# A change to a kernel

A Trainium2 kernel in raw Bass. Each change is traced through the code before it is run; then its result is given, and at the end why.

## The inputs

From the reference program:

~~~python
D_MODEL = 1024
BATCH = 1
SEQ = 256
DEPTH = 2
HEAD_DIM = 64
NSA_HEADS = 4
DIFF_HEADS = 4
FOX_HEADS = 8
NSA_WIDTH = NSA_HEADS * HEAD_DIM
DIFF_WIDTH = DIFF_HEADS * HEAD_DIM
FOX_WIDTH = FOX_HEADS * HEAD_DIM
MIX_WIDTH = NSA_WIDTH + DIFF_WIDTH + FOX_WIDTH
NSA_KV_HEADS = 1
NSA_GROUP = NSA_HEADS // NSA_KV_HEADS
NSA_BRANCHES = 3
CMP_BLOCK = 32
CMP_STRIDE = 16
CMP_HIDDEN = 256
SLC_BLOCK = 64
SLC_TOPK = 16
WINDOW = 512
DIFF_QK_DIM = HEAD_DIM // 2
DIFF_V_DIM = HEAD_DIM
D_FF = 2752
PLE_DIM = 256
ROPE_THETA = 10000.0
QUERY_BLOCK = 128
SLC_QUERY_BLOCK = 32
LN_EPS = 1e-5
NEG_BIG = -1e30
DEEPNORM_ALPHA = (2.0 * DEPTH) ** 0.25
DEEPNORM_BETA = (8.0 * DEPTH) ** -0.25
IN_SPLITS = (
    NSA_WIDTH,
    6 * NSA_KV_HEADS * HEAD_DIM,
    NSA_BRANCHES * NSA_HEADS,
    2 * DIFF_HEADS * DIFF_QK_DIM,
    2 * DIFF_HEADS * DIFF_QK_DIM,
    DIFF_HEADS * DIFF_V_DIM,
    FOX_WIDTH, FOX_WIDTH, FOX_WIDTH,
    FOX_HEADS,
)
IN_COLS = sum(IN_SPLITS)
N_MOD = 9
def setup_inputs(seed=0):
    out = dict(first_inputs(seed))
    for name, value in second_inputs(seed + 1).items():
        if name != "x":
            out[name + "_2"] = value
    return out
def setup_inputs(seed=0):
    import zlib
    import numpy as np
    out = dict(_drawn_inputs(seed))
    spreads = {}
    factors = {'fox_b_f': 51.448,
     'nsa_pos_k': 200.0,
     'nsa_pos_v': 200.0,
     'nsa_phi_k1': 28.798,
     'nsa_phi_k2': 28.361,
     'diff_lambda': 5.678,
     'diff_subln_g': 176.418,
     'ple_b_gate': 22.853,
     'conv_pw1_b_2': 8.0,
     'conv_dw_b_2': 6.09,
     'conv_ln_g_2': 3.005,
     'conv_ln_b_2': 8.0,
     'conv_pw2_b_2': 5.129,
     'attn_sink_2': 8.0,
     'nsa_phi_v1': 3.256,
     'nsa_phi_v2': 2.95}
    for name, (base, spread) in spreads.items():
        noise = np.random.default_rng([zlib.crc32(name.encode()), seed]).standard_normal(out[name].shape)
        drawn = base * np.exp(spread * noise) if base else spread * noise
        out[name] = __import__('jax').numpy.asarray(drawn.astype(out[name].dtype))
    for name, factor in factors.items():
        out[name] = (out[name] * factor).astype(out[name].dtype)
    return out
~~~

## The kernel

This version passes the check below. Parts that the changes do not touch are left out, as marked.

~~~python
import math
from contextlib import ExitStack
import numpy as np
import concourse.bass as bass
from concourse import mybir
P = 128
D = 1024
KT = D // P
S = 256
ST = S // P
DEPTH = 2
FF = 2816
FT = FF // P
Q = 512
RING = 11
STEPS = 11
LOOPS = FT // STEPS
AHEAD = 8
GROUPS = 18
NEG = -1e30
ALPHA = (2.0 * DEPTH) ** 0.25
CMP_BLOCK, CMP_STRIDE = 32, 16
# ... lines 23 to 31 stand in the diff
F32 = mybir.dt.float32
F32R = mybir.dt.float32r
# ... lines 34 to 49 left out
    at, place = 0, {}
# ... lines 51 to 57 left out
    def put(name, a, rows=slice(0, P)):
# ... lines 59 to 87 left out
    seen = (ends[None, None, :] <= np.arange(S).reshape(ST, P).T[:, :, None])
# ... lines 89 to 115 left out
def by_k(w):
    return w.reshape(-1, P, w.shape[1]).transpose(1, 0, 2)
def stream():
# ... lines 119 to 128 left out
    fills = [("ada", l, g, 8, True) for l in range(DEPTH) for g in range(GROUPS)][::-1]
    for l in range(DEPTH):
# ... lines 131 to 133 left out
        yield from (("tile", ("w_in", l), t, 2, t == T_FORGET) for t in range(2, 18))
        yield from (("values", ("w_v", l), t, 4, False) for t in range(3))
        yield ("tile", ("w_v", l), 6, 2, False)
# ... lines 137 to 143 stand in the diff
        yield fills.pop()
        yield ("ple_proj", l, 0, 4, True)
        yield ("tile", ("ple", l), 0, 8, False)
        yield from (("tile", ("ple", l), t, 2, False) for t in range(4, KT))
# ... lines 148 to 161 stand in the diff
            yield from tiles(("pw2", 0), KT)
            yield fills.pop()
        else:
            yield ("tile", ("qk", 0), 0, 4, False)
            yield from (("tile", ("qk", 0), t, 2, False) for t in range(2, 10))
# ... lines 167 to 172 stand in the diff
def raw_quarters():
    return [raw for _, _, _, n, raw in stream() for _ in range(n)]
def lay_weights(inp):
    def matrix(key):
        kind, l = key
        if kind == "w_in":
# ... lines 179 to 182 left out
            last = np.zeros((D, P), np.float32)
# ... lines 184 to 201 left out
    def gate_up(key):
        kind, l = key
        if kind in ("ffn1", "ffn2"):
            out = []
            for n in ("gate", "up"):
                w = np.zeros((D, FF), np.float32)
                a = inp[f"{kind}_w_{n}"][l]
                w[:, :a.shape[1]] = a
                out.append(w)
            return out
        w = inp["conv_pw1_w_2"][0] if kind == "conv" else inp[f"{kind[:4]}_wi_2"][l]
        h = w.shape[1] // 2
        return [w[:, :h], w[:, h:]]
    def down(key):
        kind, l = key
        if kind in ("ffn1", "ffn2"):
# ... lines 218 to 225 left out
    at = 0
    held = {}
    def once(what, key, make):
        if held.get(what, (None,))[0] != key:
            held[what] = (key, make())
        return held[what][1]
    for kind, key, t, n, _ in items:
# ... lines 233 to 238 stand in the diff
        elif kind == "tile":
            w = once("tile", key, lambda: by_k(matrix(key)))
            parts = [w[:, 4 * a:4 * a + 4, i * P:i * P + P].reshape(P, -1) for a in range(2) for i in range(t, t + n // 2)]
        elif kind == "values":
            parts = [once("values", key, lambda: by_k(matrix(key)))[:, :, 2 * t * P:2 * t * P + 2 * P].reshape(P, -1)]
        elif kind == "ada":
            parts = [once("ada", key, lambda: by_k(inp["ada_w_2"][key]))[:, :, t * Q:t * Q + Q].reshape(P, -1)]
        elif kind == "phi":
            parts = [np.concatenate([inp[m][key].reshape(CMP_BLOCK, 64, HID).transpose(1, 0, 2)
                                     for m in ("nsa_phi_k1", "nsa_phi_v1")], axis=0).reshape(P, -1)]
        elif kind == "phi2":
            k2, v2 = by_k(inp["nsa_phi_k2"][key]), by_k(inp["nsa_phi_v2"][key])
            parts = [np.concatenate([k2, k2], axis=2).reshape(P, -1), np.zeros((P, Q - 2 * P), np.float32), v2.reshape(P, -1)]
        else:
            parts = [by_k(inp["ple_w_proj"][key]).reshape(P, -1)]
# ... lines 254 to 264 left out
        self.at = {}
    def __call__(self, sem, n=1):
        self.at[sem.name] = self.at.get(sem.name, 0) + n
        return self.at[sem.name]
    def now(self, sem):
        return self.at.get(sem.name, 0)
def build(nc, weights, consts, x_in, ctx_in, p_in, out, n_quarters):
    place, width = columns()
    RAW = raw_quarters()
    FILLS = DEPTH * GROUPS
    with ExitStack() as stack:
# ... lines 276 to 279 left out
        ps = stack.enter_context(nc.psum_tensor("ps", [P, 8, 512], F32))
        raw = sb("raw", [P, RING, Q])
        high = sb("high", [P, RING, Q])
        low = sb("low", [P, RING, Q])
# ... lines 284 to 290 left out
        gated = sb("gated", [P, 2, 512])
        std = sb("std", [P, 512])
        row_buf = sb("row_buf", [P, Q])
        mods_raw = sb("mods_raw", [P, NMOD, KT, 2])
# ... lines 295 to 336 left out
        tmp = gated
        square = hidden
        wide = hidden[:, KT:2 * KT, :]
# ... lines 340 to 345 stand in the diff
        def c(name, rows=slice(0, P)):
            s, w = place[name]
            return cst[rows, s:s + w]
        def r(ap):
            return ap.bitcast(F32R)
        landed = [sem(f"quarter_landed{i}") for i in range(RING)]
# ... lines 352 to 354 left out
        quarter_done = sem("quarter_done")
        high_ready = sem("high_ready")
        low_ready = sem("low_ready")
# ... lines 358 to 370 left out
        sig_ready = sem("sig_ready")
# ... lines 372 to 378 left out
        conv_taken = sem("conv_taken")
        side_product = sem("side_product")
        side_added = sem("side_added")
# ... lines 382 to 428 left out
        rows_taken = sem("rows_taken")
        rows_turned = sem("rows_turned")
        cols_taken = sem("cols_taken")
# ... lines 432 to 460 left out
            e.finish()
# ... lines 462 to 468 stand in the diff
            return ps[:, 4 + b, :].rearrange("p (t s) -> p t s", t=2)
        def halves(T):
# ... lines 471 to 500 left out
        JOBS = mixer_jobs()
# ... lines 502 to 534 left out
        class PE:
# ... lines 536 to 547 left out
            def mm(self, out, lhsT, rhs, first, last, **kw):
                return nc.tensor.matmul(out, lhsT, rhs, start=first, stop=last, **kw)
# ... lines 550 to 555 left out
            def quarter(self, lap=None):
                q, lo = self.q, self.split + 1
                assert not RAW[q]
                self.pe.wait_ge(low_ready, lo if lap is None else lap * (4 * STEPS) + lo)
# ... lines 560 to 562 left out
            def raw_quarter(self):
                q = self.q
                assert RAW[q]
                self.pe.wait_ge(landed[q % RING], 16 * (q // RING + 1))
                self.q += 1
# ... lines 568 to 575 stand in the diff
                        for n, (o, first) in enumerate(outs):
                            if i == 0:
                                quarters.append(self.quarter(lap))
                            if coming and n == 0:
                                self.pe.wait_ge(in_ready, coming[k])
                            h, lo = quarters[n]
                            w = (h[:, i * P:i * P + P], lo[:, i * P:i * P + P])
                            m = self.mm3(o, w, self.z(k, slice(0, T)), first and k == 0, k == KT - 1, skip_group_check=True)
                            if i == 3:
                                self.done(m)
            def tile(self, o, T, lap=None, coming=None):
                self.group([(o, True)], T, lap, coming)
            def gate_up(self, j, T):
                if T == 512:
                    return [(ps[:, 2 * (j % 4) + g, :], True) for g in range(2)]
                return [(ps[:, j % 4, g * S:g * S + S], g == 0) for g in range(2)]
# ... lines 592 to 648 left out
            def stats(self, T, bank, ready, per, src):
                for k in range(KT):
                    if k % 2 == 0:
# ... lines 652 to 669 stand in the diff
                    w = self.raw_quarter()
                    strip = slice(32 * (k % 4), 32 * (k % 4) + 32)
                    self.done(self.mm(ps[strip, rows, :], cs[:, k, :], w, k < 4, k >= 4))
                self.fills += 1
            def fills_out(self):
                if self.fills:
                    self.pe.wait_ge(rows_taken, self.fills)
                if self.turns:
                    self.pe.wait_ge(cols_taken, self.turns)
# ... lines 679 to 684 left out
            def pre_norm(self, T, n, l):
# ... lines 686 to 691 stand in the diff
                    for k in (6, 7):
                        self.stat(T, 0, sq_ready, square, k, False)
                if self.turns < fills_before(l, n):
                    self.turn_rows(3)
                assert self.turns >= fills_before(l, n)
            def ple(self, l):
# ... lines 698 to 706 left out
                coming = self.coming_input(S)
                self.fills_out()
                self.group([(ps[:, d, 0:S], True) for d in range(4)], S, coming=coming)
                for d in range(4, KT):
                    self.pe.wait_ge(sig_ready, self.seen.now(sig_ready) + d - 3)
# ... lines 712 to 716 left out
            def mixer(self, l):
# ... lines 718 to 783 left out
                self.mm(ps[:, 4, 0:NC], c("swap64"), kc[:], True, True).then_inc(kc_swapped, 1)
                pe.wait_ge(kc_ready, seen(kc_ready, 2))
                pe.wait_ge(val_ready, seen(val_ready, 1))
                for t in range(ST):
                    for h in (0, 2, 1, 3):
                        q = slice(64 * (h % 2), 64 * (h % 2) + 64)
# ... lines 790 to 801 stand in the diff
                m.then_inc(cmp_out, 1)
                pe.wait_ge(forget_low, seen(forget_low, 2))
# ... lines 804 to 810 stand in the diff
                    pair = (first, first + 1)
                    t = JOBS[first][0]
                    kw = (t + 1) * P
                    own = slice(t * P, t * P + P)
                    for m in range(2):
                        for n, (a, b) in enumerate(((zh, zh), (zl, zh), (zh, zl))):
                            for j in pair:
                                qt, kt, p0, wd, _, _ = JOBS[j][1][m]
                                rows = slice(p0, p0 + wd)
                                self.mm(ps[:, score_bank(j), m * S:m * S + kw], r(halves_at(a, qt)[rows, 0, own]), r(halves_at(b, kt)[rows, 0, 0:kw]),
                                        m == 0 and n == 0, False, skip_group_check=True)
                    for j in pair:
                        for m in range(2):
                            p0, wd, _, fh = JOBS[j][1][m][2:]
                            rows = slice(p0, p0 + wd)
# ... lines 826 to 828 left out
                    for j in pair:
                        both = ps[:, score_bank(j), :].rearrange("p (m k) -> p m k", m=2)[:, :, t * P:kw]
                        self.mm(both, r(ident_r[:]), r(low_r[:].unsqueeze(1).broadcast_to([P, 2, P])), False, True,
                                skip_group_check=True).then_inc(score_ready, 1)
                def blocks(j):
# ... lines 834 to 840 stand in the diff
                    h, lo = self.quarter()
                    for t in rows:
# ... lines 843 to 889 left out
            def conv(self):
                pe, seen = self.pe, self.seen
                coming = self.coming_input(512)
# ... lines 893 to 906 stand in the diff
            def attention(self):
                pe, seen = self.pe, self.seen
                self.fills_out()
# ... lines 910 to 912 left out
                pe.wait_ge(in_ready, seen.now(in_ready))
# ... lines 914 to 928 left out
                for n in range(4):
                    self.mm(ps[:, n, :], c("swapax"), q_at[:, 2 * n:2 * n + 2, :], True, True).then_inc(swapped, 1)
                self.mm(ps[:, 4, :], c("swapax"), k_at[:, :, 0:S], True, True).then_inc(swapped, 1)
# ... lines 932 to 937 left out
                def scores(first):
                    pair = (first, first + 1)
                    for n, (a, b) in enumerate(((zh, zh), (zl, zh), (zh, zl))):
                        for j in pair:
                            t, p, g, i = JOBS2[j]
                            rows = slice(64 * i, 64 * i + 64)
# ... lines 944 to 946 left out
                    for j in pair:
                        t = JOBS2[j][0]
                        self.mm(ps[:, score_bank(j), P:2 * P] if t == 0 else ps[:, score_bank(j), 0:P], r(ident_r[:]), r((low_r if t == 0 else high_r)[:]),
                                False, True, skip_group_check=True).then_inc(score_ready, 1)
                def v_of(j, kb, v):
# ... lines 952 to 958 stand in the diff
                    self.stat(S, 0, sq_ready, square, k, False)
        @block.tensor
        def _(pe):
            stages(PE(pe))
        class Act:
# ... lines 964 to 971 left out
            def f(self, out, in_, func, **kw):
                return nc.scalar.activation(out, in_, func, **kw)
            def start(self):
                self.act.wait_ge(x_landed, 16)
            def high(self, lap=None):
                q, act = self.s, self.act
                self.s += 1
                if q >= len(RAW) or RAW[q]:
                    return
                self.n += 1
                at = 16 * (q // RING + 1)
                act.wait_ge(landed[q % RING], at if lap is None else lap * (16 * 4) + at)
                at = q - RING + 1 + RING
                act.wait_ge(quarter_done, at if lap is None else lap * (4 * STEPS) + at)
                self.f(r(high[:, q % RING, :]), raw[:, q % RING, :], ACT.Copy).then_inc(high_ready, 1)
            def ahead(self, n=0):
                while self.s < self.q + n + AHEAD:
                    self.high()
            def used(self, n):
                self.ahead(n)
                self.q += n
                self.act.wait_ge(quarter_done, self.q + RING)
# ... lines 994 to 1035 left out
            def take_rows(self):
                if self.taken == self.fills:
                    return
                self.act.wait_ge(quarter_done, self.rows_at + RING)
                if self.taken:
                    self.act.wait_ge(rows_turned, self.taken)
                self.taken += 1
                self.f(row_buf[:], ps[:, self.rows_bank, :], ACT.Copy).then_inc(rows_taken, 1)
            def fill(self, rows=4, cols=6):
                self.take_rows()
                self.q += KT
                self.rows_at, self.rows_bank = self.q, rows
                self.fills += 1
# ... lines 1049 to 1108 left out
            def mixer(self, l):
# ... lines 1110 to 1126 left out
                self.f(fl[:, 1, :], fl[:, 1, :], ACT.Ln, bias=c("eps", slice(0, 8))[:, 3:4]).then_inc(forget_act, 1)
# ... lines 1128 to 1146 left out
                self.f(kc[:], ps[:, 3, 0:NC], ACT.Copy).then_inc(kc_raw, 1)
                self.q += 1
# ... lines 1149 to 1161 stand in the diff
                        self.f(probs[:, b, m * S:m * S + (t + 1) * P], ps[:, score_bank(j), m * S:m * S + (t + 1) * P], ACT.Exp,
                               bias=neg_max[:, j, m:m + 1], accum_out=sums[:, j, m:m + 1]).then_inc(exp_done, 1)
# ... lines 1164 to 1169 stand in the diff
                self.ahead(4)
                for n in range(4, 16, 4):
                    self.act.wait_ge(quarter_done, self.q + n + RING)
# ... lines 1173 to 1183 left out
            def turn_heads(self):
                act, seen = self.act, self.seen
                for t in range(ST):
                    for b in range(2):
                        act.wait_ge(heads_turned, seen(heads_turned))
                        self.f(r(zh[:, 4 * b:4 * b + 4, t * P:t * P + P]), ps[:, 2 * t + b, :].rearrange("p (k q) -> p k q", k=4),
# ... lines 1190 to 1219 stand in the diff
                    act.wait_ge(dev_ready, seen(dev_ready))
                    self.f(square[:, k:k + 2, :], conv_out[:, k:k + 2, :], ACT.Square).then_inc(sq_ready, 1)
                self.take_rows()
                act.wait_ge(stat_ready, seen(stat_ready, 2))
                self.f(std[:], ps[:, 1, :], ACT.Sqrt, bias=c("eps")[:, 2:3]).then_inc(std_ready, 1)
                self.fill(6, 7)
                for k in range(KT):
                    act.wait_ge(scaled_ready, seen(scaled_ready))
                    self.f(conv_out[:, k, :], conv_out[:, k, :], ACT.Silu, bias=c("conv_ln_b")[:, k:k + 1]).then_inc(act_step, 1)
# ... lines 1229 to 1232 left out
            def attention(self):
# ... lines 1234 to 1256 left out
                def exps(j, b):
                    self.f(probs[:, b, :], ps[:, score_bank(j), :], ACT.Exp, bias=neg_max[:, j, 0:1], accum_out=sums[:, j, 0:1]).then_inc(exp_done, 1)
# ... lines 1259 to 1265 stand in the diff
                act, seen = self.act, self.seen
                for k in range(KT):
# ... lines 1268 to 1270 left out
                self.f(std[:, 0:S], ps[:, 0, 0:S], ACT.Sqrt, bias=c("eps")[:, 2:3]).then_inc(std_ready, 1)
        @block.scalar
        def _(act):
            stages(Act(act))
        class Dve:
# ... lines 1276 to 1283 left out
            def start(self):
                v = self.dve
                nc.vector.memset(gated[:, :, :], 0.0).then_inc(hidden_ready, RING)
                nc.vector.memset(forget_r[:], 0.0).then_inc(forget_cleared, 1)
                nc.vector.memset(row_buf[:, :], 0.0).then_inc(quarter_done, RING)
# ... lines 1289 to 1296 left out
            def low(self, lap=None):
                q = self.s
                self.s += 1
                if q >= len(RAW) or RAW[q]:
                    return
                self.n += 1
                self.dve.wait_ge(high_ready, self.n if lap is None else lap * (4 * STEPS) + self.n)
                self.tt(r(low[:, q % RING, :]), raw[:, q % RING, :], high[:, q % RING, :], ALU.subtract).then_inc(low_ready, 1)
            def ahead(self, n=0):
                while self.s < self.q + n + AHEAD:
                    self.low()
            def used(self, n):
                self.ahead(n)
                self.q += n
                self.dve.wait_ge(quarter_done, self.q + RING)
            def tt(self, out, a, b, op):
                return nc.vector.tensor_tensor(out, a, b, op)
            def stt(self, out, a, s, b, op0, op1):
                return nc.vector.scalar_tensor_tensor(out, a, s, b, op0, op1)
# ... lines 1316 to 1325 left out
            def ffn(self, T, rms=False):
# ... lines 1327 to 1331 left out
                with v.Fori(0, LOOPS) as i:
                    for j in range(STEPS):
# ... lines 1334 to 1337 left out
                        self.tt(h[:, i, j, 0:T], gated[:, j % 2, 0:T], up, ALU.mult).then_inc(hidden_ready, 1)
# ... lines 1339 to 1352 left out
            def y_wait(self, T, d):
                if self.by_tile:
                    self.used(2 if T == 512 else 4)
                elif d % 4 == 3:
# ... lines 1357 to 1374 stand in the diff
                b = c(f"ada_b{l}")[:, at * KT:at * KT + KT].unsqueeze(2).broadcast_to([P, KT, 2])
                i = self.tt(mods[:, at], mods_raw[:, at], b, ALU.add)
# ... lines 1377 to 1384 left out
            def post_norm(self, scale, eps, g, b):
                v, seen = self.dve, self.seen
                for n in range(4):
                    self.y_wait(S, 2 * n + 1)
                    self.stt(wide[:, 2 * n:2 * n + 2, 0:S], x[:, 2 * n:2 * n + 2, 0:S], scale, y_bank(n), ALU.mult, ALU.add).then_inc(z_ready, 1)
# ... lines 1390 to 1400 left out
                for m in range(KT + 2):
                    if m < KT:
                        self.stt(x[:, m, 0:S], wide[:, m, 0:S], g[:, m:m + 1], rstd[:, 0:S], ALU.mult, ALU.mult).then_inc(scaled_ready, 1)
# ... lines 1404 to 1459 left out
            def mixer(self, l):
# ... lines 1461 to 1512 left out
                self.tt(kc[:], kc[:], kc_t[:], ALU.add).then_inc(kc_ready, 1)
                v.wait_ge(cmp_scores, seen(cmp_scores))
                add = c("cmp_add").rearrange("p (t c) -> p t c", t=ST).unsqueeze(2).broadcast_to([P, ST, 2, NC])
# ... lines 1516 to 1524 left out
                for t in range(ST):
# ... lines 1526 to 1536 stand in the diff
                                cmp_s[:, 4 * t:4 * t + 4].unsqueeze(2).broadcast_to([P, 4, 64]), ALU.mult)
# ... lines 1538 to 1543 left out
                def take(j, b):
                    t, maps, kind, at = JOBS[j]
# ... lines 1546 to 1556 left out
                    if kind in ("fox", "diff0"):
                        self.tt(dst, src, cf, ALU.mult).then_inc(out_taken, 1)
                    else:
                        half = tmp[:, 0, 0:P].rearrange("p (m d) -> p m d", m=2)
                        self.tt(half, src, cf, ALU.mult).then_inc(out_taken, 1)
# ... lines 1562 to 1572 left out
                nc.vector.tensor_reduce(rms[:].rearrange("p (t h) -> p t h", t=ST), sq, AX.X, ALU.add).then_inc(rms_in, 1)
                v.wait_ge(rms_act, seen(rms_act))
                self.link(nc.vector.reciprocal(rms[:], rms[:]))
                for t in range(ST):
# ... lines 1577 to 1582 stand in the diff
                v, seen = self.dve, self.seen
                for t in range(ST):
                    for b in range(2):
                        v.wait_ge(heads_ready, seen(heads_ready))
                        rows = slice(t * P, t * P + P)
                        self.tt(r(zl[:, 4 * b:4 * b + 4, rows]), ps[:, 2 * t + b, :].rearrange("p (k q) -> p k q", k=4),
                                zh[:, 4 * b:4 * b + 4, rows], ALU.subtract).then_inc(in_ready, 1)
# ... lines 1590 to 1606 left out
            def residual(self, T, g):
# ... lines 1608 to 1610 left out
                for k, h, cols in pieces(T):
                    if h == 0 and (T == 512 or k % 2 == 0):
                        self.y_wait(T, k if T == 512 else k + 1)
                    self.stt(x[:, k, cols], y_tile(T, k)[:, cols], mods[:, g, k, h:h + 1], x[:, k, cols], ALU.mult, ALU.add).then_inc(res_ready, 1)
                v.wait_ge(res_ready, seen(res_ready, KT * T // S))
            def conv(self):
# ... lines 1617 to 1622 left out
                def gate(n):
                    v.wait_ge(sig_ready, seen(sig_ready))
# ... lines 1625 to 1666 stand in the diff
                self.ahead()
                self.link(self.tt(cmp_s[:], c("pw2_b"), mods[:, 5, :, 0], ALU.mult))
# ... lines 1669 to 1673 left out
            def low_by_pool(self, n):
                for q in range(self.q, self.q + n):
                    assert not RAW[q] and q >= self.s - n
                    if q >= self.s:
                        self.n += 1
                self.s = max(self.s, self.q + n)
            def attention(self):
# ... lines 1681 to 1696 left out
                def maxima(j, b):
# ... lines 1698 to 1700 left out
                    self.ts(neg_max[:, j, 0:1], coef[:, j, 0:1], c("sink")[:, h:h + 1], -1.0, ALU.max, ALU.mult).then_inc(max_ready, 1)
                def copy(j, b):
                    nc.vector.tensor_copy(probs_t[:, b, :], ps[:, 3 + b, :]).then_inc(probs_t_ready, 1)
                def take(j, b):
# ... lines 1705 to 1709 left out
                    v.wait_ge(out_ready, seen(out_ready))
# ... lines 1711 to 1716 stand in the diff
                v, seen = self.dve, self.seen
# ... lines 1718 to 1723 left out
        def _(dve):
            stages(Dve(dve))
        @block.gpsimd
        def _(pool):
            pool.dma_start(ple_p[:], p_in).then_inc(rest_landed, 16)
            pool.dma_start(x[:, :, S:512], ctx_in).then_inc(rest_landed, 16)
            first = 0
            for kind, key, _, n, _ in stream():
# ... lines 1732 to 1749 stand in the diff
                    if t == 0:
# ... lines 1751 to 1758 stand in the diff
            pool.wait_ge(stored, 16)
# ... lines 1760 to 1779 left out
~~~

## The check

Each version is built for the chip and then run in the instruction-level simulator with its race detector on. The run must end, and the outputs must be finite and agree with the reference within bounds. A version can fail by a data race, a semaphore race, a deadlock, NaN or inf, wrong values, a read of memory that it has not written, or a refusal by the build. The simulator fills memory that was never written with NaN and refuses most reads of bytes that still belong to an earlier tile. The race detector takes semaphore waits and drains, with what follows from them, as order. Queue order serves between TensorE's matmuls and transposes, except in the row-tile case below; on another engine it does not order a compute instruction's write after an earlier compute instruction's read, whatever the distance. It also counts as data races, when nothing orders them, two engines on one PSUM bank and 32-partition quadrant, reads included; two matmuls from different row tiles of one tiling mode into one bank and quadrant; and two Pool instructions in which different Q7 cores both read or both write the same 16 partitions, the cores being counted from each operand's start partition. A wait on an engine's compute instruction covers its earlier compute instructions. Most reads of SBUF or PSUM bytes last written under another tensor's name are refused, padding included.

## Change 1, to the kernel above

~~~diff
--- before.py
+++ after.py
@@ -23,9 +23,9 @@
 NC = (S - CMP_BLOCK) // CMP_STRIDE + 1
 HID = 256
 TAPS = 31
-SIDE = 9
-CONV_FILLS = (2,) * 8
+SIDES = (0, 7, 9, 9, 9, 9, 9, 13)
 LATE_FILLS = 3
+COLS = 4
 PAD = (TAPS - 1) // 2
 NMOD = 9
 PITCH = 32
@@ -137,7 +137,6 @@
         yield ("phi", l, 0, 16, True)
         yield ("phi2", l, 0, 2, True)
         yield fills.pop()
-        yield fills.pop()
         yield from tiles(("w_out", l), KT)
         yield fills.pop()
         yield from ffn(("ffn2", l))
@@ -148,14 +147,13 @@
         if l == DEPTH - 1:
             yield fills.pop()
     for l in range(DEPTH):
-        if l > 0:
-            yield fills.pop()
+        yield fills.pop()
         yield from ffn(("ffn1_2", l))
         yield fills.pop()
         if l == 0:
             for t in range(KT):
-                yield ("up", ("conv", 0), t, 4, False)
-                for _ in range(CONV_FILLS[t]):
+                for a in range(2):
+                    yield ("up_half", ("conv", 0), (t, a), 2, False)
                     yield fills.pop()
             yield fills.pop()
             yield fills.pop()
@@ -167,6 +165,7 @@
             yield ("values", ("v", 0), 0, 4, False)
             for _ in range(LATE_FILLS):
                 yield fills.pop()
+            yield fills.pop()
             yield from tiles(("wo", 0), KT)
         yield from ffn(("ffn2_2", l))
     assert not fills
@@ -233,6 +232,10 @@
         if kind == "up":
             g, u = once("up", key, lambda: [by_k(w) for w in gate_up(key)])
             parts = [w[:, 4 * a:4 * a + 4, i * P:i * P + P].reshape(P, -1) for a in range(2) for i in range(t, t + n // 4) for w in (g, u)]
+        elif kind == "up_half":
+            g, u = once("up", key, lambda: [by_k(w) for w in gate_up(key)])
+            i, a = t
+            parts = [w[:, 4 * a:4 * a + 4, i * P:i * P + P].reshape(P, -1) for w in (g, u)]
         elif kind == "down":
             w = once("down", key, lambda: by_k(down(key)))
             parts = [w[:, i, a * Q:a * Q + Q] for a in range(2) for i in range(t, t + n // 2)]
@@ -340,6 +343,7 @@
         conv_in = carve(0, KT, 2, S + 2 * PAD)
         conv_out = carve(KT * 2 * (S + 2 * PAD), KT, 512)
         side = carve(KT * 2 * (S + 2 * PAD) + KT * 512, 4, 512)
+        side_before = [sum(SIDES[:n]) for n in range(KT)]
         q_at = carve(0, KT, S)
         k_at = carve(2048, 2, 512)
         v_at = carve(3072, 4, 256)
@@ -462,7 +466,7 @@
         def fills_before(l, n):
             return GROUPS * l + 6 * n + (4 if (n, l) != (2, 1) else 6)
         def has_fill(n, l):
-            return (n, l) not in ((0, 0), (2, 1))
+            return (n, l) != (2, 1)
         def y_tile(T, d):
             return ps[:, d, :] if T == 512 else ps[:, 4 + d // 2, d % 2 * S:d % 2 * S + S]
         def y_bank(b):
@@ -568,8 +572,8 @@
                 return raw[:, q % RING, :]
             def done(self, mm):
                 mm.then_inc(quarter_done, 1)
-            def group(self, outs, T, lap=None, coming=None):
-                for a in range(2):
+            def group(self, outs, T, lap=None, coming=None, halves=(0, 1)):
+                for a in halves:
                     quarters = []
                     for i in range(4):
                         k = 4 * a + i
@@ -652,18 +656,19 @@
                         self.pe.wait_ge(ready, self.seen(ready, per))
                     m = self.mm(ps[:, bank, 0:T], c("mean"), src[:, k, 0:T], k == 0, k == KT - 1)
                 m.then_inc(stat_ready, 1)
-            def turn_rows(self, bank):
+            def turn_rows(self, bank, places=1):
                 if self.turns == self.fills:
                     return
-                if self.turns:
-                    self.pe.wait_ge(cols_taken, self.turns)
+                if self.turns >= places:
+                    self.pe.wait_ge(cols_taken, self.turns - places + 1)
+                at = 8 * (self.turns % places)
                 self.turns += 1
                 self.pe.wait_ge(rows_taken, self.turns)
                 for i in range(4):
-                    m = self.mm(ps[:, bank, 2 * i:2 * i + 2], row_buf[:, i * P:i * P + P], c("row_sel"), True, True)
+                    m = self.mm(ps[:, bank, at + 2 * i:at + 2 * i + 2], row_buf[:, i * P:i * P + P], c("row_sel"), True, True)
                 m.then_inc(rows_turned, 1)
-            def fill(self, rows=4, cols=6):
-                self.turn_rows(cols)
+            def fill(self, rows=4, cols=6, places=1):
+                self.turn_rows(cols, places)
                 if self.fills == 0:
                     self.pe.wait_ge(cs_ready, 1)
                 for k in range(KT):
@@ -686,6 +691,7 @@
                 if (n, l) == (0, 0):
                     for k in range(KT):
                         self.stat(T, 0, sq_ready, square, k, False)
+                    self.fill(1, 2)
                 else:
                     if has_fill(n, l):
                         self.fill(1, 2)
@@ -790,12 +796,10 @@
                         at = (2 * t + h // 2) * 16
                         m = self.mm(ps[:, 5 + h % 2, at:at + NC], proj[q, T_NQ + h // 2, t * P:t * P + P], kc[q, :], True, True)
                 m.then_inc(cmp_scores, 1)
-                self.fill(0, 1)
                 pe.wait_ge(cmp_probs, seen(cmp_probs))
                 for t in range(ST):
                     m = nc.tensor.transpose(ps[:, 7, t * P:t * P + P], sc[:, t, :, :].rearrange("p a b -> p (a b)"), c("ident"))
                 m.then_inc(cmp_turned, 1)
-                self.fill(4, 3)
                 pe.wait_ge(cmp_t, seen(cmp_t))
                 for t in range(ST):
                     m = self.mm(ps[:, 7, t * 256:t * 256 + 256], pc_t[:, t, :], vc_diag[:], True, True)
@@ -804,7 +808,6 @@
                 pe.wait_ge(qk_low, seen(qk_low, 8))
                 if l == 0:
                     pe.wait_ge(masks_ready, 3)
-                self.fills_out()
                 def scores(first):
                     if first == 2:
                         pe.wait_ge(cmp_taken, l + 1)
@@ -834,7 +837,9 @@
                     t, maps, _, _ = JOBS[j]
                     return [(m, kb, m * S + kb * P, v) for m, (_, _, _, _, v, _) in enumerate(maps) for kb in range(t + 1)]
                 self.jobs(len(JOBS), 2, scores, blocks, lambda j, kb, v: val[:, kb, v:v + 64], lambda j: JOBS[j][0] + 1)
+                self.fill(7, 4)
                 self.turn_heads()
+                self.fills_out()
                 self.square_product(S, rms=False)
             def values(self, o, rows):
                 for a in range(4):
@@ -893,14 +898,14 @@
                 for n in range(KT):
                     if n >= 2:
                         pe.wait_ge(conv_taken, seen.now(conv_taken) + n - 1)
-                    self.group([(ps[:, 2 * (n % 2) + g, :], True) for g in range(2)], 512, coming=coming if n == 0 else None)
-                    for _ in range(CONV_FILLS[n]):
-                        self.fill(6, 7)
+                    for a in range(2):
+                        self.group([(ps[:, 2 * (n % 2) + g, :], True) for g in range(2)], 512, coming=coming if n == 0 else None, halves=(a,))
+                        self.fill(6, 7, COLS)
                 seen(conv_taken, KT)
                 self.stats(512, 0, z_ready, 2, conv_out)
-                self.fill(6, 7)
+                self.fill(6, 7, COLS)
                 self.stats(512, 1, sq_ready, 1, square)
-                self.fill(6, 7)
+                self.fill(6, 7, COLS)
                 coming = self.coming_input(S)
                 self.fills_out()
                 self.square_product(512, coming)
@@ -952,7 +957,9 @@
                     t, p, g, i = JOBS2[j]
                     return v_at[:, kb, 64 * (2 * p + i):64 * (2 * p + i) + 64]
                 self.jobs(len(JOBS2), 1, scores, lambda j: [(0, kb, kb * P, None) for kb in range(4)], v_of, lambda j: 4)
+                self.fill(7, 4)
                 self.turn_heads()
+                self.fills_out()
                 self.square_product(S)
             def finish(self):
                 for k in (6, 7):
@@ -1149,13 +1156,10 @@
                 act.wait_ge(cmp_in, seen(cmp_in))
                 self.f(sc[:].rearrange("p t h c -> p (t h) c")[:, :, 0:NC], sc[:].rearrange("p t h c -> p (t h) c")[:, :, 0:NC],
                        ACT.Exp).then_inc(cmp_exp, 1)
-                self.fill(0, 1)
                 act.wait_ge(cmp_turned, seen(cmp_turned))
                 self.f(pc_t.rearrange("p t q -> p (t q)"), ps[:, 7, 0:S], ACT.Copy).then_inc(cmp_t, 1)
-                self.take_rows()
-                self.fill(4, 3)
-                self.ahead()
-                self.take_rows()
+                self.fill(7, 4)
+                self.ahead(-5)
                 def exps(j, b):
                     t, maps, _, _ = JOBS[j]
                     for m in range(2):
@@ -1164,6 +1168,7 @@
                 self.jobs(len(JOBS), exps)
                 act.wait_ge(rms_in, seen(rms_in))
                 self.f(rms[:], rms[:], ACT.Sqrt, bias=c("eps")[:, 1:2], scale=1.0 / 64).then_inc(rms_act, 1)
+                self.take_rows()
                 self.turn_heads()
                 self.last_product()
             def last_product(self):
@@ -1190,30 +1195,50 @@
                                ACT.Copy).then_inc(heads_ready, 1)
             def residual(self, T, g):
                 pass
+            def next_high(self):
+                while RAW[self.s]:
+                    self.s += 1
+                self.high()
+            def gate_of(self, n):
+                self.act.wait_ge(quarter_done, self.q + RING)
+                if n >= 2:
+                    self.act.wait_ge(conv_taken, self.seen.now(conv_taken) + n - 1)
+                self.f(gated[:, n % 2, :], ps[:, 2 * (n % 2) + 1, :], ACT.Sigmoid,
+                       bias=c("pw1_b")[:, KT + n:KT + n + 1]).then_inc(sig_ready, 1)
             def conv(self):
                 act, seen = self.act, self.seen
-                for n in range(KT):
-                    self.ahead(4)
-                    self.take_rows()
-                    self.used(4)
-                    if n >= 2:
-                        act.wait_ge(conv_taken, seen.now(conv_taken) + n - 1)
-                    self.f(gated[:, n % 2, :], ps[:, 2 * (n % 2) + 1, :], ACT.Sigmoid,
-                           bias=c("pw1_b")[:, KT + n:KT + n + 1]).then_inc(sig_ready, 1)
-                    for _ in range(CONV_FILLS[n]):
-                        self.fill(6, 7)
-                    if n == 0:
-                        continue
+                w = c("conv_w").rearrange("p (k t) -> p k t", k=KT)
+                for n in range(2):
+                    while self.s < self.q + 2:
+                        self.next_high()
+                    self.q += 2
+                    self.fill(6, 7)
+                    self.next_high()
+                    self.next_high()
+                    self.q += 2
+                    self.gate_of(n)
+                    self.fill(6, 7)
+                for n in range(1, KT):
                     act.wait_ge(conv_taken, seen.now(conv_taken) + n + 1)
-                    w = c("conv_w").rearrange("p (k t) -> p k t", k=KT)
-                    for t in range(SIDE):
-                        at = SIDE * (n - 1) + t
+                    for t in range(SIDES[n]):
+                        at = side_before[n] + t
                         if at >= 4:
                             act.wait_ge(side_added, at - 3)
                         self.f(side[:, at % 4, :].rearrange("p (a s) -> p a s", a=2), conv_in[:, n, :, t:t + S], ACT.Copy,
                                scale=w[:, n, t:t + 1]).then_inc(side_product, 1)
-                        if t < 4 and n < KT - 1:
-                            self.ahead(t + 1 - AHEAD)
+                        if n == KT - 1:
+                            continue
+                        if t in (0, 1, 3, 4):
+                            self.next_high()
+                        if t == 2:
+                            self.q += 2
+                            self.fill(6, 7)
+                        if t == 5:
+                            self.take_rows()
+                            self.q += 2
+                        if t == 6:
+                            self.gate_of(n + 1)
+                            self.fill(6, 7)
                 seen(conv_taken, KT)
                 self.fill(6, 7)
                 for k in range(0, KT, 2):
@@ -1259,7 +1284,9 @@
                     t, p, g, i = JOBS2[j]
                     h = 4 * (2 * p + i) + g
                     self.f(sink_e[:, j:j + 1], c("sink")[:, h:h + 1], ACT.Exp, bias=neg_max[:, j, 0:1]).then_inc(sink_ready, 1)
+                self.fill(7, 4)
                 self.jobs(len(JOBS2), exps)
+                self.take_rows()
                 self.turn_heads()
                 self.by_tile = True
             def finish(self):
@@ -1357,18 +1384,19 @@
                     self.dve.wait_ge(quarter_done, self.q - (2 if d == 3 else 0) + RING)
                 else:
                     self.dve.wait_ge(y_ready, self.seen(y_ready))
-            def take_cols(self, bank):
+            def take_cols(self, bank, places=1):
                 if self.taken == self.fills:
                     return
                 g = self.taken % GROUPS
+                at = 8 * (self.taken % places)
                 self.taken += 1
                 self.dve.wait_ge(rows_turned, self.taken)
-                nc.vector.tensor_copy(mods_raw[:].rearrange("p a k c -> p (a k c)")[:, 8 * g:8 * g + 8], ps[:, bank, 0:8]).then_inc(cols_taken, 1)
+                nc.vector.tensor_copy(mods_raw[:].rearrange("p a k c -> p (a k c)")[:, 8 * g:8 * g + 8], ps[:, bank, at:at + 8]).then_inc(cols_taken, 1)
                 if g % 2 == 1:
                     self.dve.wait_ge(cols_taken, self.taken)
                     self.modulation((self.taken - 1) // GROUPS, g // 2)
-            def fill(self, rows=4, cols=6):
-                self.take_cols(cols)
+            def fill(self, rows=4, cols=6, places=1):
+                self.take_cols(cols, places)
                 self.q += KT
                 self.fills += 1
             def modulation(self, l, at):
@@ -1526,11 +1554,10 @@
                     mul = c("cmp_mul")[:, t * NC:t * NC + NC].unsqueeze(1).broadcast_to([P, 4, NC])
                     i = self.tt(sc[:, t, :, 0:NC], sc[:, t, :, 0:NC], mul, ALU.mult)
                 i.then_inc(cmp_probs, 1)
-                self.fill(0, 1)
                 g = gates[:].rearrange("p t (h b) -> p t h b", h=4)
                 self.link(self.tt(cmp_s[:].rearrange("p (t h) -> p t h", t=ST), cmp_m[:].rearrange("p (t h) -> p t h", t=ST), g[:, :, :, 0], ALU.mult))
-                self.fill(4, 3)
-                self.ahead()
+                while self.s < self.q + KT + 3:
+                    self.low()
                 v.wait_ge(cmp_out, seen(cmp_out))
                 for t in range(ST):
                     i = self.tt(heads[:, t, 0:256].rearrange("p (h d) -> p h d", h=4), ps[:, 7, t * 256:t * 256 + 256].rearrange("p (h d) -> p h d", h=4),
@@ -1577,6 +1604,7 @@
                     self.link(self.tt(od[:, t], od[:, t], rms[:, 4 * t:4 * t + 4].unsqueeze(2).broadcast_to([P, 4, 64]), ALU.mult))
                     i = self.tt(od[:, t], od[:, t], subg[:].unsqueeze(1).broadcast_to([P, 4, 64]), ALU.mult)
                 i.then_inc(heads_whole, 1)
+                self.fill(7, 4)
                 self.turn_heads()
                 self.last_product()
             def turn_heads(self):
@@ -1625,42 +1653,52 @@
                     self.stt(conv_in[:, n, :, PAD:PAD + S], ps[:, 2 * (n % 2), :].rearrange("p (a s) -> p a s", a=2), c("pw1_b")[:, n:n + 1],
                              gated[:, n % 2, :].rearrange("p (a s) -> p a s", a=2), ALU.add, ALU.mult).then_inc(conv_taken, 1)
                     v.wait_ge(conv_taken, seen(conv_taken))
-                self.used(4)
+                def next_gate(n):
+                    self.low_by_pool(2)
+                    self.q += 2
+                    self.fill(6, 7, COLS)
+                    self.low_by_pool(2)
+                    self.q += 2
+                    v.wait_ge(quarter_done, self.q + RING)
+                    gate(n)
+                self.used(2)
+                self.fill(6, 7, COLS)
+                self.used(2)
                 gate(0)
                 for n in range(KT):
-                    for _ in range(CONV_FILLS[n]):
-                        self.fill(6, 7)
-                    if n < KT - 1:
-                        self.low_by_pool(4)
-                        self.q += 4
-                        v.wait_ge(quarter_done, self.q + RING)
-                        gate(n + 1)
+                    self.fill(6, 7, COLS)
+                    if 0 < n < KT - 1:
+                        next_gate(n + 1)
                     acc = ps[:, 4 + n % 2, :].rearrange("p (a s) -> p a s", a=2)
                     part = conv_out[:, n, :].rearrange("p (a s) -> p a s", a=2)
+                    first = SIDES[n]
                     if n == 0:
                         self.link(self.ts(acc, conv_in[:, n, :, 0:S], w[:, n, 0:1], c("conv_b")[:, n:n + 1], ALU.mult, ALU.add))
+                        first = 1
                     else:
-                        v.wait_ge(side_added, SIDE * n)
-                    for t in range(SIDE if n else 1, TAPS):
+                        v.wait_ge(side_added, side_before[n] + SIDES[n])
+                    for t in range(first, TAPS):
                         last = t == TAPS - 1
-                        i = self.stt(part if last else acc, conv_in[:, n, :, t:t + S], w[:, n, t:t + 1], part if n and t == SIDE else acc, ALU.mult, ALU.add)
+                        i = self.stt(part if last else acc, conv_in[:, n, :, t:t + S], w[:, n, t:t + 1], part if n and t == first else acc, ALU.mult, ALU.add)
                         if last:
                             i.then_inc(z_ready, 1)
                         else:
                             self.link(i)
+                        if n == 0 and t == PAD - 1:
+                            next_gate(1)
                 v.wait_ge(low_ready, self.n)
                 v.wait_ge(z_ready, seen(z_ready, KT))
                 v.wait_ge(stat_ready, seen(stat_ready))
                 for k in range(0, KT, 2):
                     self.tt(conv_out[:, k:k + 2, :], conv_out[:, k:k + 2, :], ps[:, 0, :].unsqueeze(1).broadcast_to([P, 2, 512]), ALU.subtract).then_inc(dev_ready, 1)
-                self.fill(6, 7)
+                self.fill(6, 7, COLS)
                 v.wait_ge(dev_ready, seen(dev_ready, 4))
                 seen(stat_ready)
                 v.wait_ge(std_ready, seen(std_ready))
                 self.link(nc.vector.reciprocal(rstd[:], std[:]))
                 for k in range(KT):
                     self.stt(conv_out[:, k, :], conv_out[:, k, :], c("conv_ln_g")[:, k:k + 1], rstd[:], ALU.mult, ALU.mult).then_inc(scaled_ready, 1)
-                self.fill(6, 7)
+                self.fill(6, 7, COLS)
                 for k in range(KT):
                     v.wait_ge(norm_ready, seen(norm_ready))
                     self.tt(r(zl[:, k, :]), conv_out[:, k, :], zh[:, k, :], ALU.subtract).then_inc(in_ready, 1)
@@ -1711,6 +1749,7 @@
                     self.ts(heads[:, t, 64 * h:64 * h + 64], ps[:, 5 + b, 0:64], coef[:, j, 1:2], None, ALU.mult).then_inc(out_taken, 1)
                 self.jobs(len(JOBS2), maxima, copy, take)
                 self.ts(rms[:, 0:1], coef[:, 0, 0:1], 1.0, None, ALU.mult).then_inc(heads_whole, 1)
+                self.fill(7, 4)
                 self.turn_heads()
                 self.last_product()
             def finish(self):
@@ -1732,18 +1771,18 @@
                 if key == ("conv", 0):
                     break
                 first += n
-            starts = [first + 4 * n + KT * sum(CONV_FILLS[:n]) for n in range(KT)]
+            starts = [first + (2 + KT) * h for h in range(2 * KT)]
             def low_of(n, i):
-                q = starts[n] + i
+                q = starts[2 * n + i // 2] + i % 2
                 pool.wait_ge(high_ready, sum(not a for a in RAW[:q + 1]))
                 nc.gpsimd.tensor_tensor(r(low[:, q % RING, :]), raw[:, q % RING, :], high[:, q % RING, :], ALU.subtract).then_inc(low_ready, 1)
-            pool.wait_ge(low_ready, sum(not a for a in RAW[:starts[1]]))
+            pool.wait_ge(low_ready, sum(not a for a in RAW[:starts[2]]))
             for i in range(4):
                 low_of(1, i)
             for n in range(1, KT):
                 part = conv_out[:, n, :]
-                for t in range(SIDE):
-                    at = SIDE * (n - 1) + t
+                for t in range(SIDES[n]):
+                    at = side_before[n] + t
                     pool.wait_ge(side_product, at + 1)
                     if at:
                         pool.wait_ge(side_added, at)
@@ -1751,8 +1790,8 @@
                         nc.gpsimd.tensor_scalar(part, side[:, at % 4, :], c("conv_b")[:, n:n + 1], None, ALU.add).then_inc(side_added, 1)
                     else:
                         nc.gpsimd.tensor_tensor(part, part, side[:, at % 4, :], ALU.add).then_inc(side_added, 1)
-                    if t < 4 and n < KT - 1:
-                        low_of(n + 1, t)
+                    if t in (0, 1, 3, 4) and n < KT - 1:
+                        low_of(n + 1, (0, 1, None, 2, 3)[t])
             pool.wait_ge(result_ready, 1)
             pool.wait_ge(rest_landed, 32)
             pool.dma_start(out, wide[:, :, 0:S]).then_inc(stored, 16)
~~~

### Trace

1. Hunks in order.
- Constants: `SIDE` and `CONV_FILLS` give way to `SIDES = (0, 7, 9, 9, 9, 9, 9, 13)` and `COLS = 4`.
- `stream`: one mixer fill is dropped; a fill now precedes `ffn1_2` for l = 0; conv becomes 16 times (`up_half` of 2 quarters, one fill); one fill is added before `wo`.
- `lay_weights`: `up_half`. `side_before`. `has_fill(0, 0)` becomes true.
- PE: `group` takes `halves`; `turn_rows` and `fill` take `places`; `fill(1, 2)` in `pre_norm` (0, 0); mixer fills `(0, 1)`, `(4, 3)` and `fills_out` go, `fill(7, 4)` and `fills_out` surround `turn_heads`; conv uses `fill(6, 7, COLS)`; attention gains `fill(7, 4)`.
- Act: the same fill moves, `next_high`, `gate_of`, a new conv loop.
- Dve: `take_cols` takes `places`, fill moves, `next_gate`, tap start `first`.
- Pool: `starts`, `low_of`, `SIDES`.
- Touched, among others: PSUM banks 1, 2, 4, 6, 7; `row_buf`, `mods_raw`, `side`; `cols_taken`, `rows_turned`, `rows_taken`, `quarter_done`, `low_ready`, `side_added`.

2. Fill count. The mixer loses one per layer (−2); `ffn1_2` at l = 0 gains one, `wo` gains one; conv keeps 16. `assert not fills` holds. PE loses two mixer fills and gains one per layer, plus `pre_norm` (0, 0) and attention: the same total. `assert self.turns >= fills_before(l, n)` needs the count of earlier fills, and those lines are left out.

3. `up_half` layout. Parts are `(g, u)` for one `a`; `group` with `halves=(a,)` takes two quarters at `i == 0`, in that order. The start flag is `first and k == 0`, so only a = 0 opens banks `2 * (n % 2) + g`, which are 0 to 3. The fill between the halves writes banks 6 and 7, so its start flags clear no bits of an open group.

4. Side counts. `side_before` = 0, 0, 7, 16, 25, 34, 43, 52; the total is 65. Act at n = 1: `at` 0 to 6, and `side_added >= at - 3` from `at` = 4 frees slot `at % 4`. At n = 7: `at` 52 to 64. Dve waits for `side_before[n] + SIDES[n]`: 7 at n = 1, 34 at n = 4, 65 at n = 7, each the last Pool add of that tile. The first Dve tap is `SIDES[n]`, so taps 0 to 30 are each used once. Since 7 exceeds 6, Act reaches `t == 6` at n = 1. The counts agree.

5. Pool quarters. `starts[h] = first + 10 * h`; `low_of(1, i)` gives first + 20, 21, 30, 31, the four split quarters of n = 1. Taps 0, 1, 3, 4 map to 0, 1, 2, 3. Dve's `used(2)` looks ahead to q + 10, short of first + 10, so up to there Dve has made only first and first + 1 of the conv quarters; the second `used(2)` stops at first + 20. Pool's opening wait on `low_ready` covers these four.

6. What does `places` do to the PE wait? Before: `if self.turns: self.pe.wait_ge(cols_taken, self.turns)`, so every turn waited for all earlier Dve copies out of the column bank. After: `self.pe.wait_ge(cols_taken, self.turns - places + 1)`. With `places` = 4 and T turns done, PE waits for `cols_taken >= T - 3`. That covers the copy of turn T − 3, which used the same 8 columns. The copies of turns T − 2, T − 1 and T are not covered.

7. Which bytes? Turn T + 1 writes `ps[:, 7, at + 2 * i:at + 2 * i + 2]` with `at = 8 * (T % 4)`. The stationary operand `row_buf[:, i * P:i * P + P]` has 128 columns, so all four quadrants are written. Dve's copy number T reads `ps[:, 7, at:at + 8]` with `at = 8 * ((T - 1) % 4)` on all partitions. The columns differ; bank and quadrants are the same. The Trainium skill, "PSUM — Partial Sum Buffer", states that two engines collide on one bank and quadrant even at disjoint columns, and that PSUM is to be guarded by bank, not by address. The check counts this as a data race.

8. Does another wait order copy T before turn T + 1? Run the conv fills, numbering halves h = 2n + a, with F fills before conv.
- PE fill h = 0: any pending turn goes to bank 7; fills become F + 1.
- PE fill h = 1: turn F + 1. Dve's second `fill(6, 7, COLS)`, after `gate(0)`, waits `rows_turned >= F + 1` and copies.
- PE group (1, 0) needs `low_ready` for first + 20 and 21, which Pool increments. Pool's wait covers Dve's low of first + 11, issued in `used(2)` before `gate(0)` and so before that copy.
- PE fill h = 2: turn F + 2 waits `cols_taken >= F - 2` and `rows_taken >= F + 2`.

9. The `rows_taken` path. Act's `take_rows` waits `quarter_done` and `rows_turned >= taken`, both raised by PE. Take F + 2 sits in Act's first fill of n = 1. Act's earlier conv waits are `landed`, `quarter_done` and `gate_of(0)`, where `n >= 2` is false. Its first wait on Dve is `conv_taken >= now + 2`, after the opening loop. PE's own `conv_taken` wait starts at n = 2. No wait leads from Dve's copy F + 1 to PE's turn F + 2; in the other direction, the copy waits only for `rows_turned >= F + 1`. A TensorE write and a VectorE read of bank 7 are therefore unordered.

10. Middle trip, n = 3. PE waits `conv_taken >= now + 2`, that is `gate(1)`, then turns F + 6 at h = 6. Act's take F + 6 falls at n = 2, t = 2, after `conv_taken >= now + 3`, that is `gate(2)`. Dve's copy F + 4 precedes `gate(2)`; copy F + 5 follows it. Turn F + 6 is again unordered with copy F + 5. The last conv fill is closed by `fills_out`, but the pattern has recurred by then.

11. Earlier places: the mixer `fill(7, 4)`. PE writes bank 7 after `jobs`; Dve's read of bank 7 after `cmp_out` is covered by `pe.wait_ge(cmp_taken, l + 1)` at `first == 2`. The turn into bank 4 depends on Dve's last `probs_t` copy from bank `3 + b`; the `jobs` and `turn_heads` bodies of PE are left out. `fills_out` waits `rows_taken >= fills` and `cols_taken >= turns`; Act's `take_rows` and Dve's `fill` both precede their `turn_heads`, so no cycle forms there.

12. Ring in the mixer. Act calls `fill` first, so `ahead(-5)` reaches q + 8 + 3, the bound of Dve's `self.q + KT + 3`. The furthest quarter is q + 10; `high` waits `quarter_done >= q' + 1`, which asks for quarter q − 1, done before `jobs`. Eleven quarters fit `RING` = 11, so `jobs` is not blocked.

13. Conv progress. Turn F + 2 needs Act's take, which needs PE's fill h = 1 only. Dve's `next_gate(1)` at `t == PAD - 1` needs turn F + 2 and group (1, 1), which need Pool lows and Act highs not gated on anything Dve does after `gate(0)`. That chain advances.

14. Weighing. Counts, layout and ring close. The left-out `jobs` lines and the `fills_before` assert remain open. The fault of steps 6 to 10 depends on missing order, not on timing, so it holds on every schedule: turn F + 2 against copy F + 1 on bank 7, at the third conv fill. The run should stop there with a PSUM bank conflict reported as a data race.

Verdict before the run: it fails with a data race (chance of passing: 5 in 100).

### Result

The version failed with a data race.

~~~text
PsumBankConflict: PSUM bank conflict (core 0): PE WRITE(ps) and the earlier DVE READ(ps) both use PSUM bank 7, partitions 0-31, and nothing orders them: the earlier instruction is DVE instruction #1737 and engine PE is only synchronized with DVE instructions through #1735.
Prior Instruction I-28958 : DVE TensorCopy wait:S[rows_turned]>=12 out=[dt.float32@mods_raw_set+88:[[144, 128], [1, 8]]] in=[dt.float32@ps_set+3608:[[4096, 128], [1, 8]]]  update:S[cols_taken]++1
Current Instruction I-12778 :  PE Matmult wait:S[rows_taken]>=13 out=[dt.float32@ps_set+3584:[[4096, 128], [1, 2]]] in=[dt.float32@cst_set+640:[[3626, 128], [1, 2]], dt.float32@row_buf_set:[[512, 128], [1, 128]]] start_tensor_calc=True stop_tensor_calc=True tile_size=(128, 128) tile_position=(0, 0) 
~~~

## Trying a fix

Steps 6 to 9 found this fault with F = 11: DVE's TensorCopy after `rows_turned` 12 reads bank 7 at column 24; PE's turn 13, at `rows_taken` 13, writes column 0. PE must wait for every earlier copy; each turn fills all quadrants, so separate columns cannot replace that wait.

~~~diff
--- before.py
+++ after.py
@@ -660,6 +660,6 @@
                 if self.turns == self.fills:
                     return
-                if self.turns >= places:
-                    self.pe.wait_ge(cols_taken, self.turns - places + 1)
+                if self.turns:
+                    self.pe.wait_ge(cols_taken, self.turns)
                 at = 8 * (self.turns % places)
                 self.turns += 1
~~~

Turn T + 1 now follows copy T, so bank 7 has one user at a time for all COLS callers. The new risk is a cycle: in conv, turn F + 2n + 2 needs the copy at the top of Dve's trip n, which needs only turn F + 2n + 1; `next_gate` then copies turn F + 2n + 2 before waiting for the second half. No cycle appears. The later attention fill and left-out lines, never reached by the failed run, weigh against it. Chance of passing: 77 in 100.

The patched version passed the check.

The pass confirms that making PE wait for all earlier `cols_taken` closes the bank 7 race, and that no cycle through this wait stops the checked run; the patched version was not run on a chip. The patch cures the fault. It gives up PE's starting a turn before Dve's earlier copies are done, so the four column places still rotate but allow no extra overlap. The half-tile fills and `SIDES` stay.

## Why change 1 failed

Separate columns of one PSUM bank do not separate engines. The Trainium skill, "PSUM — Partial Sum Buffer", states that two engines on one bank and quadrant collide even at disjoint columns, with an error status and wrong reads; a run on a chip would meet this whenever the two overlap in time (not run). Before the change, `if self.turns: self.pe.wait_ge(cols_taken, self.turns)` protected bank 7.

The trace in hindsight. The forecast before the run was right. Steps 6 and 7 decided it, and steps 8, 9 and 14 named the pair that was reported. Of the 36 fills, 25 come from conv onward (16 + 2 + 1 in layer 0, 1 + 1 + 3 + 1 in layer 1), so F = 11, and step 14's "at the third conv fill" is exact. The failed run had already passed the build, with every `fills_before` assert in it, and the mixers, which settled there what steps 2 and 11 left to unprinted lines. The patched version then ran through the attention fill and to the end.

To carry over. When a wait between two engines that use PSUM is relaxed because successive results rotate through different columns, check whether those columns share a bank and quadrant; if so, each access must still be ordered, by that wait or by another, after every earlier access of that bank and quadrant by another engine.
